# A change to a kernel

A Trainium2 kernel in Tile. Each change is traced through the code before it is run; then its result is given, and at the end why.

## The inputs

From the reference program:

~~~python
D_MODEL = 2048
BATCH = 1
SEQ = 512
DEPTH = 1
CHUNK = 64
N_META = 16
D_RWKV = 1024
RWKV_HEAD = 64
N_RWKV_HEADS = D_RWKV // RWKV_HEAD
D_DECAY_LORA = 64
D_AAA_LORA = 64
D_CONV = 1024
CONV_GROUP = 64
CONV_WIDTH = 3
RMS_EPS = 1e-6
LNX_EPS = 64e-5
RW_COLS = 4 * D_RWKV + D_DECAY_LORA + D_AAA_LORA
CV_COLS = 4 * D_CONV
IN_COLS = RW_COLS + CV_COLS
D_MIX = D_RWKV + D_CONV
kernel_name = "hymba_rwkv7_shortconv_block"
_drawn_inputs = setup_inputs
def setup_inputs(seed: int = 0) -> dict:
    key = jax.random.key(seed)
    ks = jax.random.split(key, 20)
    f32 = jnp.float32
    x = jax.random.normal(ks[0], (BATCH, SEQ, D_MODEL), f32)
    meta_tokens = jax.random.normal(ks[1], (N_META, D_MODEL), f32)
    norm_in_g = 1.0 + 0.05 * jax.random.normal(ks[2], (DEPTH, D_MODEL), f32)
    w_in = jax.random.normal(ks[3], (DEPTH, D_MODEL, IN_COLS), f32) * D_MODEL ** -0.5
    mu_shift = jax.random.uniform(ks[4], (DEPTH, RW_COLS), f32)
    w0 = jax.random.uniform(ks[5], (DEPTH, D_RWKV), f32, minval=-6.0, maxval=1.0)
    w_lora_up = jax.random.normal(ks[6], (DEPTH, D_DECAY_LORA, D_RWKV), f32) * D_DECAY_LORA ** -0.5
    a0 = 0.1 * jax.random.normal(ks[7], (DEPTH, D_RWKV), f32)
    a_lora_up = jax.random.normal(ks[8], (DEPTH, D_AAA_LORA, D_RWKV), f32) * D_AAA_LORA ** -0.5
    k_k = 0.85 + 0.05 * jax.random.normal(ks[9], (DEPTH, D_RWKV), f32)
    k_a = 1.0 + 0.05 * jax.random.normal(ks[10], (DEPTH, D_RWKV), f32)
    r_k = 0.1 * jax.random.normal(ks[11], (DEPTH, N_RWKV_HEADS, RWKV_HEAD), f32)
    lnx_g = 1.0 + 0.05 * jax.random.normal(ks[12], (DEPTH, D_RWKV), f32)
    lnx_b = 0.01 * jax.random.normal(ks[13], (DEPTH, D_RWKV), f32)
    conv_w = jax.random.normal(ks[14], (DEPTH, CONV_WIDTH, D_CONV), f32) * CONV_WIDTH ** -0.5
    w_out = jax.random.normal(ks[15], (DEPTH, D_MIX, D_MODEL), f32) * D_MIX ** -0.5
    norm_f_g = 1.0 + 0.05 * jax.random.normal(ks[16], (D_MODEL,), f32)
    return {"x": x, "meta_tokens": meta_tokens, "norm_in_g": norm_in_g, "w_in": w_in,
            "mu_shift": mu_shift, "w0": w0, "w_lora_up": w_lora_up, "a0": a0,
            "a_lora_up": a_lora_up, "k_k": k_k, "k_a": k_a, "r_k": r_k,
            "lnx_g": lnx_g, "lnx_b": lnx_b, "conv_w": conv_w, "w_out": w_out,
            "norm_f_g": norm_f_g}
def setup_inputs(seed=0):
    import zlib
    import numpy as np
    out = dict(_drawn_inputs(seed))
    spreads = {}
    factors = {'w_lora_up': 3.754,
     'a0': 5.063,
     'k_k': 12.272,
     'k_a': 3.761,
     'lnx_g': 3.981,
     'lnx_b': 28.445}
    for name, (base, spread) in spreads.items():
        noise = np.random.default_rng([zlib.crc32(name.encode()), seed]).standard_normal(out[name].shape)
        drawn = base * np.exp(spread * noise) if base else spread * noise
        out[name] = __import__('jax').numpy.asarray(drawn.astype(out[name].dtype))
    for name, factor in factors.items():
        out[name] = (out[name] * factor).astype(out[name].dtype)
    return out
~~~

## The kernel

This version passes the check below. Parts that the changes do not touch are left out, as marked.

~~~python
from contextlib import ExitStack, nullcontext
import numpy as np
import concourse.bass as bass
import concourse.tile as tile
from concourse import mybir
from concourse._compat import with_exitstack
F32 = mybir.dt.float32
F32R = mybir.dt.float32r
I32 = mybir.dt.int32
AF = mybir.ActivationFunctionType
ALU = mybir.AluOpType
AX = mybir.AxisListType
PSUM = bass.MemoryType.PSUM
DRAM = bass.MemoryType.DRAM
P = 128
DM = 2048
KT = DM // P
SEQ = 512
META = 16
L = SEQ + META
CH = 64
NCH = SEQ // CH + 1
LP = NCH * CH
NPAIR = 8
ALPHA = -0.3032653298563167
RMS_EPS = 1e-6
LNX_EPS = 64e-5
C_ID, C_GM, C_BM, C_ON = 0, 128, 384, 512
C_N = 513
V_NG, V_MU, V_W0, V_A0, V_KK, V_KA, V_LG, V_LB, V_RK, V_CW = 0, 16, 49, 57, 65, 73, 81, 89, 97, 105
V_N = 129
BLK = CH * 16 + 16
OPW = 6 * CH
O_A, O_B, O_R, O_X = (0, 128), (64, 192), 256, 320
SCR = NCH * 8 * BLK + 64
FW = dict(
# ... lines 37 to 39 left out
AHEAD, WEIGHTS = 6000, 3000
# ... lines 41 to 61 left out
LX = 576
OUT_SHIFT = 40
def shift_of(what, i, part):
    if what == "out":
        return OUT_SHIFT
    if what in ("B", "gc"):
        return 16
    return 32
@with_exitstack
def hymba_kernel(ctx: ExitStack, tc: tile.TileContext, xt, xtok, front, w_in, w_out, pv, lup, cst, msk, gf, out):
    nc = tc.nc
    ctx.enter_context(tc.manual_schedule(engines={mybir.EngineType.PE}))
    cp = ctx.enter_context(tc.tile_pool(name="cp", bufs=1))
    dp = ctx.enter_context(tc.tile_pool(name="dp", bufs=2, space=DRAM))
    wp = ctx.enter_context(tc.tile_pool(name="wp", bufs=3))
    pvt = cp.tile([P, V_N], F32, name="pvt")
    cs = cp.tile([P, C_N], F32, name="cs")
    mhalf = cp.tile([P, 8], F32, name="mhalf")
# ... lines 80 to 82 left out
    opd = [dp.tile([NCH * P * OPW], F32, tag=f"opd{j}", name=f"opd{j}", bufs=1) for j in range(NPAIR)]
    rbd = [dp.tile([P, SEQ], F32, tag=f"rbd{j}", name=f"rbd{j}", bufs=1) for j in range(NPAIR)]
    gated = [dp.tile([P, SEQ], F32, tag=f"gated{j}", name=f"gated{j}", bufs=1) for j in range(NPAIR)]
    vd = dp.tile([NCH * P * NPAIR * CH], F32, tag="vd", name="vd", bufs=1)
    bd = dp.tile([(NCH - 1) * P * NPAIR * P], F32, tag="bd", name="bd", bufs=1)
    yd = dp.tile([2 * NPAIR * CH, SEQ], F32, tag="yd", name="yd", bufs=1)
    mixd = {j: dp.tile([P, SEQ], F32, tag=f"mixd{j}", name=f"mixd{j}", bufs=1) for j in range(NPAIR, KT)}
    def col(off, i=0):
        return pvt[:, off + i : off + i + 1]
    def rsqrt(y, v):
        nc.gpsimd.tensor_tensor(out=y, in0=v, in1=mhalf[:, 0 : v.shape[1]], op=ALU.pow)
# ... lines 94 to 105 left out
    N_IN = len(stream)
# ... lines 107 to 109 left out
    def parts_of(kind, name):
        t = wp.tile([P, 2 * 512 + 64], F32R, tag="hl", name=name, bufs=6)
        o = shift_of(*kind)
        return t[:, o : o + 512], t[:, o + 512 : o + 1024]
    def kind_of(j):
        if j >= N_IN:
            return "out", 0, 0
        return plan[j % 4] + (j // 4 * 2,) if j < 8 else plan[j // 2] + (j % 2 * 2,)
    def split_w(q, rq, eng):
        what, i, half = kind_of(q // 2)
        hi, lo = parts_of((what, i, half + q % 2), f"w{q}")
        nc.scalar.copy(hi, rq)
        low[q] = eng.tensor_tensor(out=lo, in0=rq, in1=hi.bitcast(F32), op=ALU.subtract).ins
        quarters[q] = (hi, lo)
    def prefetch(upto):
        while state["next"] < min(upto, len(stream) if chain else N_IN):
            j = state["next"]
            raw = chain[j - N_IN] if j >= N_IN else wp.tile([P, 1024], F32, tag="raw", name=f"wr{j}", bufs=3)
            state["dma"] = nc.sync.dma_start(raw, stream[j]).ins
            with tc.high_priority(offset=WEIGHTS):
                for q in range(2):
                    split_w(2 * j + q, raw[:, q * 512 : (q + 1) * 512], nc.vector)
            state["next"] = j + 1
    keep = ctx.enter_context(tc.tile_pool(name="keep", bufs=1, side="right"))
    ph2 = ExitStack()
    cq = ph2.enter_context(tc.tile_pool(name="cq", bufs=1, side="right", reuse_waits="tile"))
    ph1 = ExitStack()
    xp = ph1.enter_context(tc.tile_pool(name="xp", bufs=1))
    xh = xp.tile([P, KT, LX], F32R, name="xh")
    xl = xp.tile([P, KT, LX], F32R, name="xl")
    rs = xp.tile([P, L], F32, name="rs")
    rst = xp.tile([P, 4], F32, name="rst")
    rsx = cq.tile([P, 2 * META], F32, name="rsx")
    la = cq.tile([P, 2, L], F32R, name="la")
    omm = xp.tile([P, 33], F32, name="omm")
    hv = xp.tile([P, 6, 8], F32, name="hv")
    hl = cp.tile([P, 2, 8], F32, name="hl")
    smask = cq.tile([P, NCH, CH], F32, name="smask")
    pm = ph1.enter_context(tc.tile_pool(name="pm", bufs=4, space=PSUM))
    pz = ph1.enter_context(tc.tile_pool(name="pz", bufs=2, space=PSUM))
    pi = ph1.enter_context(tc.tile_pool(name="pi", bufs=1, space=PSUM))
    scr_x = [dp.tile([SCR], F32, tag=f"sx{b}", name=f"sx{b}", bufs=1) for b in range(2)]
    tp = ph1.enter_context(tc.tile_pool(name="tp", bufs=1))
    def tr(name, dt=F32):
        return cq.tile([P, LP], dt, tag="tr", name=name, bufs=5)
    def tm(name):
        return tp.tile([P, LP], F32, tag="tm", name=name, bufs=3)
    warm = tp.tile([P, 1], F32, name="warm")
    nc.gpsimd.memset(warm, 0.0)
    cold = tp.tile([P, P], F32, tag="tm", name="cold", bufs=3)
    nc.vector.memset(cold, 0.0)
    pwarm = pi.tile([P, 512], F32, tag="ser", name="pwarm")
    for n in range(8):
        nc.tensor.matmul(pwarm[:, n % 4 * P : n % 4 * P + P], cold, cold, start=True, stop=True)
    accd = cq.tile([P, L], F32, tag="k", name="accd")
    raw = {}
    def view(tag, n):
        dims = {
            "v": [P, LP], "vs": [P, NCH, CH], "ar": [P, NCH, 2, CH], "bk": [P, NCH, 3, CH], "g": [P, SEQ],
            "r0": [P, SEQ], "xT0": [P, NCH, CH], "xT1": [P, NCH, CH], "e1": [P, NCH, CH + 1], "bt": [P, 2, NCH - 1, CH],
        }.get(tag, [P, 2, NCH, P])
        t = cq.tile(dims, F32, tag=tag, name=f"in_{tag}", bufs=2 if tag[0:2] == "xT" else 1)
        return bass.AP(tensor=t.tensor, offset=t.offset, ap=[list(t.ap[0]), [1, n]])
    def load_x(tag, a, n):
        t = view(tag, n * L)
        nc.sync.dma_start(t.rearrange("p (k l) -> p k l", k=n), xt[:, a : a + n, :])
        for k in range(n):
            raw[a + k] = t[:, k * L : (k + 1) * L]
    def split_x(kt, cols=slice(0, L)):
        gain = ng[:, kt : kt + 1]
        nc.scalar.activation(xh[:, kt, cols], raw[kt][:, cols], AF.Copy, scale=gain)
        return nc.vector.scalar_tensor_tensor(
            out=xl[:, kt, cols], in0=raw[kt][:, cols], scalar=gain, in1=xh[:, kt, cols].bitcast(F32),
            op0=ALU.mult, op1=ALU.subtract,
        ).ins
    def square_x(kt, first=False):
        sq = accd if first else tr(f"sqx{kt}")[:, 0:L]
        nc.scalar.activation(sq, raw[kt], AF.Square)
        if not first:
            nc.vector.tensor_tensor(out=accd, in0=accd, in1=sq, op=ALU.add)
    def load_w(n, tag):
        t = view(tag, 512)
        nc.sync.dma_start(t, stream[n][:, 512:1024])
        return t
    def split_piece(n, a, t):
        hi, lo = quarters[2 * n]
        cols = slice(a, a + t.shape[1])
        nc.scalar.copy(hi[:, cols], t)
        nc.vector.tensor_tensor(out=lo[:, cols], in0=t, in1=hi[:, cols].bitcast(F32), op=ALU.subtract)
# ... lines 199 to 278 left out
    FULL = ((0, 272), (272, L))
    TAIL = ((14, 272), (272, L))
    REAL = ((META, L),)
    HALF, EX = META + SEQ // 2, 2 * META
    WIDE = {"full": (L + EX, L, L + META + 2), "tail": (L + 4, L, L + 2)}
    def copy_meta():
        for o, x, a, b in ((0, xh, META - 2, META), (2, xl, META - 2, META), (4, xh, 0, META - 2), (META + 2, xl, 0, META - 2)):
            nc.scalar.copy(xh[:, :, L + o : L + o + b - a], x[:, :, a:b].bitcast(F32))
    def copy_scale():
        for o, a, b in ((0, META - 2, META), (2, META - 2, META), (4, 0, META - 2), (META + 2, 0, META - 2)):
            nc.scalar.copy(rsx[:, o : o + b - a], rs[:, a:b])
        nc.scalar.copy(rst, rsx[:, 0:4])
# ... lines 291 to 317 left out
    def banks(ranges, name, pool, tag):
        return [pool.tile([P, b - a], F32, tag=tag, name=f"ps_{name}_{r}") for r, (a, b) in enumerate(ranges)]
    def next_banks():
        what, i = plan[state["tile"] + 1]
        return [pm.tile([P, 512], F32, tag="main", name=f"ps_{what}{i}_{r}") for r in range(2)]
# ... lines 323 to 337 left out
    def scaled(ranges, ps, dst, base):
        if len(ranges) == 2 and ps[0].shape[1] == SEQ // 2:
            n = ps[1].shape[1] - SEQ // 2
            e = (tp if n == 4 else cq).tile([P, n], F32, tag=f"ex{n}", name="ex", bufs=2)
# ... lines 342 to 356 left out
    def shift_full(ps, m, name, dst):
        pr = tp.tile([P, L + 1], F32, tag="pr", name=f"pr_{name}", bufs=2)
        nc.gpsimd.memset(pr[:, 0:1], 0.0)
        scaled(FULL, ps, pr, -1)
        sh = tm(f"sh_{name}")[:, 0:L]
        nc.scalar.activation(sh, pr[:, 0:L], AF.Copy, scale=col(V_MU, m))
        for (a, b), d in dst:
            nc.vector.scalar_tensor_tensor(
                out=d, in0=pr[:, a + 1 : b + 1], scalar=omm[:, m : m + 1], in1=sh[:, a:b], op0=ALU.mult, op1=ALU.add
            )
    def shift_real(ps, m, name, dst):
        pr = tp.tile([P, L + 1], F32, tag="pr", name=f"pr_{name}", bufs=2)
        scaled(TAIL, ps, pr, 14)
        sh = tm(f"sh_{name}")[:, 0:SEQ]
        nc.scalar.activation(sh, pr[:, 1 : SEQ + 1], AF.Copy, scale=col(V_MU, m))
        nc.vector.scalar_tensor_tensor(
            out=dst, in0=pr[:, 2 : SEQ + 2], scalar=omm[:, m : m + 1], in1=sh, op0=ALU.mult, op1=ALU.add
        )
    def padded(t):
        return (((0, META), t[:, 0:META]), ((META, L), t[:, CH:LP]))
    def gate(g, name):
        th = tm(f"th_{name}")[:, 0:SEQ]
        nc.scalar.activation(th, g, AF.Tanh, scale=0.5)
        nc.vector.scalar_tensor_tensor(out=g, in0=th, scalar=1.0, in1=g, op0=ALU.add, op1=ALU.mult)
    def use_lora(ps):
        pre = tm("lora_pre")[:, 0:L]
        shift_full(ps, 32, "lora", (((0, L), pre),))
        th = tr("lora_th")[0:64, 0:L]
        al = tr("lora_al")[0:64, 0:L]
        nc.scalar.activation(th, pre[0:64], AF.Tanh)
        nc.vector.tensor_copy(al, pre[64:128])
        for j, t in enumerate((th, al)):
            nc.scalar.copy(la[0:64, j], t)
            nc.vector.tensor_tensor(out=la[64:128, j], in0=t, in1=la[0:64, j].bitcast(F32), op=ALU.subtract)
    got = {}
    def behind_of(what):
        return tc.issue_after(state.pop(what)) if what in state else nullcontext()
    def use(what, i, ps):
        if what == "lora":
            use_lora(ps)
        elif what in ("k", "v"):
            t = cq.tile([P, LP], F32, tag=what, name=f"{what}{i}")
# ... lines 399 to 401 left out
        elif what in ("r", "g"):
            t = cq.tile([P, SEQ], F32, tag=f"r{i % 2}" if what == "r" else "g", name=f"{what}{i}")
            shift_real(ps, tile_of[what] + i, f"{what}{i}", t)
            if what == "g":
                gate(t, f"r{i}")
                later(20000 if i % 2 else 8000, lambda: nc.sync.dma_start(gated[i], t))
            got[what, i] = t
        elif what == "C":
# ... lines 410 to 412 left out
        elif what == "h":
# ... lines 414 to 418 left out
            cv = tp.tile([P, SEQ], F32, tag="cw", name=f"cv{i}")
# ... lines 420 to 428 left out
        elif what == "B":
            b = tm(f"b{i}")[:, 0:SEQ] if i else tp.tile([P, SEQ], F32, tag="bg", name="b0")
            scaled(REAL, ps, b, META)
            got[what, i] = b
            if i:
                nc.gpsimd.tensor_tensor(out=got["h", i], in0=got["h", i], in1=b, op=ALU.mult)
        else:
            cv = got["h", i]
            g = tm(f"gc{i}")[:, 0:SEQ] if i < NPAIR - 1 else tp.tile([P, SEQ], F32, tag="bg", name=f"gc{i}")
            with behind_of("split"):
                scaled(REAL, ps, g, META)
            gate(g, f"c{i}")
            o = direct.get(8 + i, cv)
            nc.vector.scalar_tensor_tensor(out=o, in0=cv, scalar=0.5, in1=g, op0=ALU.mult, op1=ALU.mult)
            if o is cv:
                later(9000, lambda: nc.sync.dma_start(mixd[8 + i], cv), False)
        ready.add((what, i))
    ready = set()
    direct = {}
    def token_scale_sums():
        pss = pi.tile([P, 8], F32, tag="misc", name="pss")
        for j, (a, b) in enumerate(((0, 128), (128, 256), (256, 384), (384, 512), (512, L))):
            nc.tensor.matmul(pss[0 : b - a, j : j + 1], accd[:, a:b], cs[:, C_ON : C_ON + 1], start=True, stop=True)
        var = tp.tile([P, 3, 8], F32, tag="nv", name="var0")
        nc.gpsimd.memset(var[:, 0], 1.0)
        for a, b, n in ((0, 4, P), (4, 5, META)):
            nc.vector.tensor_scalar(
                out=var[:n, 0, a:b], in0=pss[:n, a:b], scalar1=1.0 / DM, scalar2=RMS_EPS, op0=ALU.mult, op1=ALU.add
            )
        rsqrt(var[:, 1], var[:, 0])
        yb = cq.tile([P, 5, P], F32, tag="gt0", name="yb")
        nc.gpsimd.tensor_copy(yb, var[:, 1, 0:5].unsqueeze(2).to_broadcast([P, 5, P]))
        return yb
    def token_scale(yb, part):
        prs = pi.tile([P, 512], F32, tag="misc", name="prs")
        if part == 0:
            for j in range(4):
                nc.tensor.transpose(prs[:, j * P : (j + 1) * P], yb[:, j], ident)
            nc.vector.tensor_copy(rs[:, 0:512], prs)
        else:
            nc.tensor.transpose(prs[:, 0:META], yb[0:META, 4], ident[0:META, 0:META])
            nc.vector.tensor_copy(rs[:, 512:L], prs[:, 0:META])
            copy_scale()
            copy_meta()
    def mains():
# ... lines 474 to 476 left out
        pd = [pi.tile([P, SEQ], F32, tag="ser", name="ps_B0")]
        four = ((pa, FULL), (pb, FULL), (pc, TAIL), (pd, REAL))
        for k in range(4):
            for n, (ps, rg) in enumerate(four):
                if k == n == 0:
                    hi, lo = quarters[0]
                    for ww, xx, first in ((hi, xh, True), (lo, xh, False), (hi, xl, False)):
                        for p, (a, b) in zip(ps, rg):
                            nc.tensor.matmul(p, ww[:, 0:P], xx[:, 0, a:b], start=first, stop=False)
                            yield (b - a) * 0.43
                    continue
# ... lines 488 to 519 left out
    clock = [0.0]
    def later(ns, fn, waits=True):
        pending.append((clock[0] + ns, fn, waits))
        pending.sort(key=lambda e: e[0])
    def run_pending(upto):
        while pending and pending[0][0] <= upto:
            fn = pending.pop(0)[1]
            with tc.issue_after(state["dma"]):
                fn()
    def flush():
        held = [e for e in pending if not e[2]]
        pending[:] = [e for e in pending if e[2]]
        run_pending(float("inf"))
        pending[:] = held
    def step():
        t = next(flow, None)
        if t is None:
            run_pending(float("inf"))
        else:
            clock[0] += t
            run_pending(clock[0])
        return t
    def fill(ns):
        while ns > 0:
            seen = len(ready)
            t = step()
            if t is None:
                return
            ns -= t
            if len(ready) > seen:
                ns += FW["evac"]
    def until(*key):
        while key not in ready:
            step()
    def low_rank(i, j, up, w0, name, pad):
# ... lines 555 to 557 left out
        for a, b in ((0, 272), (272, L)):
            z = pz.tile([P, b - a], F32, tag="tz", name=f"{name}_{a}")
            nc.tensor.matmul(z, hi[:, j], la[:, j, a:b], start=True, stop=False)
            nc.tensor.matmul(z, lo[:, j], la[:, j, a:b], start=False, stop=True)
            with tc.high_priority(offset=AHEAD):
# ... lines 563 to 565 left out
                else:
                    nc.scalar.activation(t[:, 5 * CH : LP], z, AF.Tanh, bias=w0, scale=0.5)
            fill(FW["lora"])
        return t
    def ahead():
        return tc.high_priority(offset=AHEAD)
    def c3(t):
        return t.rearrange("p (c s) -> p c s", s=CH)
    def lora_up(i):
        raw = cq.tile([P, 2, P], F32, tag="lur", name=f"lur{i}")
        hi = cq.tile([P, 2, P], F32R, tag="luh", name=f"luh{i}")
        lo = cq.tile([P, 2, P], F32R, tag="lul", name=f"lul{i}")
        nc.sync.dma_start(raw, lup[i])
        nc.scalar.copy(hi, raw)
        nc.vector.tensor_tensor(out=lo, in0=raw, in1=hi.bitcast(F32), op=ALU.subtract)
        return hi, lo
    heads = [(h, slice(64 * h, 64 * h + 64), slice(64 - 64 * h, 128 - 64 * h)) for h in range(2)]
    place = [(i % 2) * 4 + i // 2 for i in range(NPAIR)]
    dd = keep.tile([P, NCH, NPAIR], F32, name="dd")
    def spot(i, row, rows_n, c0, cn, step, o, n):
        d = opd[i]
        return bass.AP(
            tensor=d.tensor, offset=d.offset + (c0 * P + row) * OPW + o, ap=[[OPW, rows_n], [step * P * OPW, cn], [1, n]]
        )
    def stash(i, src, o, n, row=0, rows_n=P, c0=0, cn=NCH, step=1):
        nc.sync.dma_start(spot(i, row, rows_n, c0, cn, step, o, n), src)
    def behind(dst, src):
        with tc.issue_after(state["dma"]):
            nc.sync.dma_start(dst, src)
    def stash_later(ns, *a):
        later(ns, lambda: stash(*a))
    def second_level(z):
        return [t[:, 256:512].rearrange("p (q k s) -> p q k s", q=2, s=32) for t in z]
    def prepare(i):
# ... lines 600 to 602 left out
        ar = cq.tile([P, NCH, 2, CH], F32, tag="ar", name=f"ar{i}")
        bk = cq.tile([P, NCH, 3, CH], F32, tag="bk", name=f"bk{i}")
        e1 = cq.tile([P, NCH, CH + 1], F32, tag="e1", name=f"e1{i}")
        up = lora_up(i)
        fill(FW["start"] if i else 6700)
        tz = low_rank(i, 0, up, hv[:, 0, i : i + 1], f"tz{i}", -1.0)
        ta = low_rank(i, 1, up, hv[:, 1, i : i + 1], f"ta{i}", 0.0)
# ... lines 610 to 641 left out
        nc.scalar.activation(sq, k, AF.Square, scale=col(V_KK, i))
        fill(FW["gram_b" if p else "gram"] + FW["meta"].get(i, 0))
        late = state["step"] > 48
        early = None
        if not p and "levels" in state:
            assert late
            early = next_banks()
            state["out"] = state["levels"].pop(0)(second_level(early))
        gt = cq.tile([P, 2, NCH, P], F32, tag=f"gt{p}", name=f"gt{i}")
        nc.gpsimd.memset(gt[:, :, 0, META:P], 0.0)
        def gram(z, c, c0):
            for h, hs, ho in heads:
                nc.tensor.matmul(
                    z[h][:, c - c0],
                    bk[hs, c, h : h + 2, :].rearrange("p a s -> p (a s)"),
                    ar[hs, c].rearrange("p a s -> p (a s)"),
                    start=True, stop=True,
                )
# ... lines 660 to 685 left out
        def sums_of(z):
            return head_sums(z[0][:, 96 : 96 + NS], sq, NS), head_sums(z[1][:, 96 : 96 + P], r, P)
        def head_sums(z, x, n):
            for j in range(4):
                nc.tensor.matmul(
                    z[32 * j : 32 * j + 32], cs[:, C_BM + 48 : C_BM + 80], x[:, j * n : (j + 1) * n],
                    start=True, stop=True, tile_position=(0, 32 * j),
                )
            return z
        def masked(z, c0, c1):
            with ahead():
                for h in range(2):
                    nc.vector.tensor_tensor(
                        out=gt[:, h, c0:c1],
                        in0=z[h],
                        in1=gmask[:, h].unsqueeze(1).to_broadcast([P, c1 - c0, P]),
                        op=ALU.mult,
                    )
        NS = LP // 4
# ... lines 705 to 708 left out
        za = [pz.tile([P, 4, P], F32, tag="tz", name=f"g{i}_1_{h}") for h in range(2)]
        zc = [pi.tile([P, 4, P], F32, tag=("misc", "ser")[h], name=f"g{i}_5_{h}") for h in range(2)]
# ... lines 711 to 715 left out
        masked(zc, 5, 9)
        fill(FW["gram2"] - FW["meta"].get(i, 0) + FW["misc"])
        bt = cq.tile([P, 2, NCH - 1, CH], F32, tag="bt", name=f"bt{i}")
        for a in range(2):
            nc.vector.transpose(bt[:, a], bk[:, 0 : NCH - 1, a])
        sg = dp.tile([SCR], F32, tag="sg", name=f"sg{i}")
        sn = dp.tile([2 * LP], F32, tag="sn", name=f"sn{i}")
        sx = scr_x[i % 2]
        def rows(t, h):
            slots = ((0, 0, NCH),) if h == 0 else ((NCH, 1, NCH - 1), (2 * NCH - 1, 0, 1))
            return [
                (c, n, bass.AP(tensor=t.tensor, offset=t.offset + o * 4 * BLK, ap=[[CH, CH], [4 * BLK, n], [1, CH]]))
                for o, c, n in slots
            ]
        def blocks(t):
            return bass.AP(tensor=t.tensor, offset=t.offset, ap=[[BLK, 8 * NCH], [CH, 16], [1, 16]])
# ... lines 732 to 736 left out
        NB = 8 * NCH
        d = cq.tile([NB, 256], F32, tag="d", name=f"d{i}").rearrange("p (s t) -> p s t", t=16)
        stash_later(1500, i, ar[:, :, 1], O_R, CH)
        for h, hs, ho in heads:
# ... lines 741 to 743 left out
        nd = cq.tile([NB, 16], F32, tag="nd", name=f"nd{i}")
# ... lines 745 to 747 left out
        sb = dp.tile([32 * SEQ], F32, tag="sb", name=f"sb{i}")
        copies = bass.AP(tensor=sb.tensor, offset=sb.offset, ap=[[P, 4], [SEQ, 32], [1, P]])
        spread = bass.AP(tensor=sb.tensor, offset=sb.offset, ap=[[SEQ, 32], [0, 4], [1, SEQ]])
        later(1000, lambda: nc.sync.dma_start(copies, nb))
        later(5000, lambda: nc.sync.dma_start(r, spread))
        y = cq.tile([NB, 256], F32, tag="y", name=f"y{i}").rearrange("p (s t) -> p s t", t=16)
        nc.gpsimd.memset(y, 0.0)
# ... lines 755 to 759 left out
        tt = cq.tile([NB, 64], F32, tag="tt", name=f"tt{i}")
# ... lines 761 to 763 left out
        def sub(x, r0, c0, dims):
            return bass.AP(tensor=x.tensor, offset=x.offset + r0 * 16 + c0, ap=[list(x.ap[0])] + dims)
# ... lines 766 to 786 left out
        xT = cq.tile([P, NCH, CH], F32, tag=f"xT{p}", name=f"xT{i}", bufs=2)
        xo = cq.tile([P, 4, 32], F32, tag=f"xo{p}", name=f"xo{i}", bufs=2)
        e1_, e12, e2_, uq, yq = (
            cq.tile([P, n], F32, tag=f"e{t}", name=f"e{t}{i}") for t, n in (("11", 64), ("12", 256), ("22", 256), ("u", 64), ("y", 64))
        )
        yy = dp.tile([64 * 256], F32, tag="yy", name=f"yy{i}")
        def corners(t, o, n):
            return bass.AP(tensor=t.tensor, offset=t.offset + 4 * BLK + 16 + o, ap=[[2 * BLK, 32], [CH, n], [1, 16]])
        def load_corner():
            nc.sync.dma_start(e12[0:32].rearrange("p (s t) -> p s t", t=16), corners(sg, 0, 16))
        def put_small():
            nc.sync.dma_start(yy.rearrange("(p f) -> p f", f=256), yf[4:68])
        def put_diagonal():
            nc.sync.dma_start(blocks(sx), y)
        def load_parts():
            nc.sync.dma_start(e1_, bass.AP(tensor=yy.tensor, offset=yy.offset, ap=[[64, 4], [512, 32], [1, 64]]))
            nc.sync.dma_start(e2_, bass.AP(tensor=yy.tensor, offset=yy.offset + 256, ap=[[0, 4], [512, 32], [1, 256]]))
        def copy_parts():
            for q in range(1, 4):
                nc.scalar.copy(e12[32 * q : 32 * q + 32], e12[0:32])
        def product(a, b, o, q):
            pq = cq.tile([P, 512], F32, tag="pq", name=f"pq{i}").rearrange("p (i j k) -> p i j k", i=2, j=16)
            nc.vector.tensor_tensor(
                out=pq, in0=sub(a, 2 * q, 0, [[16, 2], [0, 16], [1, 16]]),
                in1=sub(b, 0, 0, [[0, 2], [1, 16], [16, 16]]), op=ALU.mult,
            )
            nc.vector.tensor_reduce(
                out=o[:, 32 * q : 32 * q + 32].rearrange("p (i j) -> p i j", i=2), in_=pq, op=ALU.add, axis=AX.X
            )
        def put_parts():
            for q in range(4):
                nc.gpsimd.dma_start(
                    corners(sx, 4 * q * CH, 4), yq[32 * q : 32 * q + 32].rearrange("p (s t) -> p s t", t=16)
                )
        def load_inverse():
            for h, hs, ho in heads:
                for c, n, t in rows(sx, h):
                    nc.sync.dma_start(xT[hs, c : c + n], t)
                nc.sync.dma_start(
                    xo[96 - 64 * h : 128 - 64 * h],
                    bass.AP(
                        tensor=sx.tensor, offset=sx.offset + (NCH * h or 1) * 4 * BLK + 32 * CH + 32,
                        ap=[[CH, 32], [8 * BLK, 4], [1, 32]],
                    ),
                )
        corner, inverse = (9500, {1: 17000, 3: 13800}.get(i, 10800)) if p else (21000, 20500)
        join, gap = ((inverse + 6000, 2200) if i < 4 else (14500, 700)) if p else (31500, 2500)
        later(corner, load_corner)
        later(corner + 4500, copy_parts)
        later(inverse, put_small)
        later(inverse + 2500, load_parts)
        later(inverse + 6000, put_diagonal)
        for n, (a, b, o) in enumerate(((e1_, e12, uq), (uq, e2_, yq))):
            for q in range(2):
                later(join + gap * (2 * n + q), lambda a=a, b=b, o=o, q=q: product(a, b, o, q))
        later(join + 4 * gap, put_parts)
        later(join + 4 * gap + (13000 if p else 5500), load_inverse)
        for h, hs, ho in heads:
            for b in range(2):
                for a in range(2):
                    later(9000 + 900 * (4 * h + 2 * b + a), lambda h=h, b=b, a=a: nc.sync.dma_start(
                        bass.AP(
                            tensor=bd.tensor,
                            offset=bd.offset + (h ^ a) * (NCH - 1) * CH * NPAIR * P + place[i] * P + 64 * h + 32 * b,
                            ap=[[NPAIR * P, 32], [32 * NPAIR * P, 2 * NCH - 2], [1, 32]],
                        ),
                        bt[64 * h + 32 * b : 64 * h + 32 * b + 32, a].rearrange("p c (t s) -> p (c t) s", s=32),
                    ))
        until("v", i)
        v = got["v", i]
        def bonus_rows():
            assert ("v", i + 1) not in ready
            with tc.issue_after(low[max(low)]):
                nc.vector.tensor_tensor(out=r, in0=r, in1=v[:, CH:LP], op=ALU.mult)
        wait = 12000 if p else 9500 if i else 10500
        later(wait, bonus_rows)
        later(wait + 12000, lambda: nc.sync.dma_start(rbd[i], r))
        fill(FW["v"])
        vs = cq.tile([P, NCH, CH], F32, tag="vs", name=f"vs{i}")
        nc.vector.transpose(vs.rearrange("p c s -> p (c s)"), v)
        for b in range(4):
            for t in range(2):
                later((16500 if p else 14000) + (1300 if p else 1000) * (2 * b + t), lambda b=b, t=t: nc.sync.dma_start(
                    bass.AP(
                        tensor=vd.tensor,
                        offset=vd.offset + (64 * (1 - b // 2) + 32 * t) * NPAIR * CH + place[i] * CH + 32 * (b % 2),
                        ap=[[NPAIR * CH, 32], [P * NPAIR * CH, NCH], [1, 32]],
                    ),
                    vs[32 * b : 32 * b + 32, :, 32 * t : 32 * t + 32],
                ))
        fill(FW["vt"])
        return dict(gt=gt, xT=xT, xo=xo, i=i)
    def invert(two):
        first = two[0]["i"]
        both = range(2)
        fill(FW["solve"] + FW["more"].get(first, 0) + FW["tr"] + FW["lev"])
        quads = [(h, slice(64 * h, 64 * h + 32), slice(64 * h + 32, 64 * h + 64)) for h in range(2)]
        other = [slice(96, 128), slice(32, 64)]
        xm = [cq.tile([P, NCH - 1, 32], F32, tag=f"xm{q}", name=f"xm{two[q]['i']}") for q in both]
        def turn():
            with ahead():
                for q in both:
                    nc.vector.transpose(xm[q], two[q]["xT"][:, 1:NCH, 0:32])
        fill(FW["cp"])
        if first < NPAIR - 2:
            fill(FW["tr"])
            later(6000, turn)
        else:
            turn()
            fill(FW["tr"])
        def level_a(z):
            for q in both:
                for k in range(4):
                    for e, c in ((0, 2 * k + 2), (1, 2 * k + 1)):
                        for h, lo, hi in quads:
                            nc.tensor.matmul(
                                z[e][other[h] if e else hi, q, k], two[q]["gt"][lo, h, c, 32:CH],
                                xm[q][lo, c - 1], start=True, stop=True,
                            )
            return lambda: take_a(z)
        def take_a(z):
            tm_[:] = [cq.tile([P, 2, 4, 32], F32, tag=f"tm{e}", name=f"tm{first}_{e}") for e in both]
            with ahead():
                for e in both:
                    for h, lo, hi in quads:
                        nc.scalar.copy(tm_[e][hi], z[e][hi])
        def level_b(z):
            for q in both:
                xT, xo = two[q]["xT"], two[q]["xo"]
                for k in range(4):
                    for h, lo, hi in quads:
                        nc.tensor.matmul(
                            z[0][lo, q, k], tm_[0][hi, q, k], xT[hi, 2 * k + 2, 32:CH], start=True, stop=True
                        )
                    for h, lo, hi in quads:
# ... lines 922 to 925 left out
        def take_b(z):
            with ahead():
                for q in both:
                    for e in both:
                        for h, lo, hi in quads:
                            nc.vector.tensor_copy(two[q]["xT"][lo, 2 - e : NCH : 2, 32:CH], z[e][lo, q])
            later(5500, put_inverse)
        def put_inverse():
            for t in two:
                if t["i"] % 2 == 0:
                    stash(t["i"], t["xT"], O_X, CH)
                else:
                    for h, hs, ho in heads:
                        stash(t["i"], t["xT"][hs], O_X, CH, 64 - 64 * h, 64)
        tm_ = []
        if first < NPAIR - 2:
            state["levels"] = [level_a, level_b]
            fill(2 * FW["lev"] - 3000 + FW["out"])
            return
        for level in (level_a, level_b):
            level([pz.tile([P, 2, 4, 32], F32, tag="tz", name=f"{level.__name__}{first}_{e}") for e in both])()
            fill(FW["lev"] if level is level_a else FW["begin"] - 5000)
    def load_chunk(ch, c, pairs, ops):
        def load(i):
            t = ch.tile([P, OPW], F32, tag=f"ct{i}", name=f"ct{i}_{c}", bufs=3 if i < 4 else 2)
            nc.sync.dma_start(t, spot(i, 0, P, c, 1, 1, 0, OPW))
            ops[c, i] = t
        return [lambda i=i: load(i) for i in pairs]
    def load_shared(ch, c, ops):
        n = CH * NPAIR * CH
        uv = ch.tile([P, 2, NPAIR, CH], F32, tag="uv", name=f"uv{c}", bufs=3)
        bw = ch.tile([P, NPAIR, 2, CH], F32, tag="bw", name=f"bw{c}", bufs=2) if c < NCH - 1 else None
        ops[c] = uv, bw
        def load_v(h):
            ho = heads[h][2]
            nc.sync.dma_start(
                uv[ho, h], vd[(2 * c + h) * n : (2 * c + h + 1) * n].rearrange("(s j d) -> s j d", j=NPAIR, d=CH)
            )
        def load_b(h):
            nc.sync.dma_start(
                bw[heads[h][1]].rearrange("p j h d -> p (j h d)"),
                bass.AP(
                    tensor=bd.tensor, offset=bd.offset + (h * (NCH - 1) + c) * CH * NPAIR * P,
                    ap=[[NPAIR * P, CH], [1, NPAIR * P]],
                ),
            )
        loads = [lambda h=h: load_v(h) for h in range(2)]
        return loads + ([lambda h=h: load_b(h) for h in range(2)] if bw is not None else [])
    def spaced(start, step, loads):
        for n, load in enumerate(loads):
            later(start + step * n, load)
    def recur(ch):
        ops = {}
        for c in range(2):
            for load in load_chunk(ch, c, range(NPAIR), ops) + load_shared(ch, c, ops):
                load()
            if c == 0:
                fill(5000)
        every = [(k, e, h) for k in range(4) for e in range(2) for h in range(2)]
        states = {}
# ... lines 986 to 1002 left out
        for c in range(NCH):
            last = c == NCH - 1
            uv, bw = ops[c]
            z = [pz.tile([P, 2, 4, CH], F32, tag="tz", name=f"rz{c}_{e}") for e in range(2)]
# ... lines 1007 to 1013 left out
            pn = ch.tile([P, 2, 4, CH], F32, tag="pn", name=f"pn{c}", bufs=2)
# ... lines 1015 to 1018 left out
            if c > 1:
                zy = [pi.tile([P, 4, CH], F32, tag=tag, name=f"zy{c}_{tag}") for tag in ("ser", "misc")]
                outputs(c - 1, zy)
            else:
                fill(FW["p"])
            for k, e, h in every:
                _, hs, ho = heads[h]
# ... lines 1026 to 1035 left out
            if zy:
                norm(ch, zy, c - 1)
            fill(FW["u"])
            if last:
                norm(ch, outputs(c, [z[e][:, 0] for e in range(2)]), c)
                fill(FW["s"] + FW["mid"])
                break
            for k, e, h in every:
# ... lines 1044 to 1048 left out
            st = ch.tile([P, NPAIR, CH], F32, tag="st", name=f"st{c}", bufs=2)
# ... lines 1050 to 1061 left out
            states[c + 1] = st
            fill(FW["s"] + FW["mid"] + (FW["p"] if c else 0))
    def norm(ch, zs, c):
        nv = ch.tile([P, 4, NPAIR], F32, tag="nv", name=f"nv{c}", bufs=2)
        yc = ch.tile([P, NPAIR, CH], F32, tag="yc", name=f"yc{c}", bufs=2)
        yt = ch.tile([P, NPAIR * CH], F32, tag="yt", name=f"yt{c}", bufs=2)
        def spread(j):
            return nv[:, j].unsqueeze(2).to_broadcast([P, NPAIR, CH])
# ... lines 1070 to 1082 left out
        nc.vector.transpose(yt, yc.rearrange("p j s -> p (j s)"))
        def put():
            for b in range(4):
                nc.sync.dma_start(
                    bass.AP(
                        tensor=yd.tensor,
                        offset=yd.offset + (b // 2) * NPAIR * CH * SEQ + (c - 1) * CH + 32 * (b % 2),
                        ap=[[SEQ, 32], [32 * SEQ, 2 * NPAIR], [1, 32]],
                    ),
                    yt[32 * b : 32 * b + 32].rearrange("p (t s) -> p t s", s=32),
                )
        later(10500, put)
    for i in range(0, NPAIR, 2):
        invert([prepare(i), prepare(i + 1)])
# ... lines 1097 to 1099 left out
    with tc.tile_pool(name="ch", bufs=1, side="right", reuse_waits="tile") as ch:
        recur(ch)
    pp = ctx.enter_context(tc.tile_pool(name="pp", bufs=1, side="right", reuse_waits="tile"))
    mix = [pp.tile([P, 4, SEQ], F32, tag=f"R{m}", name=f"mix{m}") for m in range(4)]
# ... lines 1104 to 1107 left out
    gp = pt.enter_context(tc.tile_pool(name="gp", bufs=1, side="right", reuse_waits="tile"))
    parts = {}
    HT = SEQ // 2
    T0, T1 = slice(0, HT), slice(HT, SEQ)
    def split_mix(j):
        n = HT if j < NPAIR else SEQ
        parts[j] = [pp.tile([P, n], F32R, name=f"m{a}{j}") for a in range(2)]
        mh, ml = parts[j]
        raw = mix[j // 4][:, j % 4]
        if j < NPAIR:
            rb = gp.tile([P, SEQ], F32, tag="rb", name=f"rb{j}", bufs=3)
            gg = gp.tile([P, SEQ], F32, tag="gg", name=f"gg{j}", bufs=3)
# ... lines 1120 to 1134 left out
    def quarter(k, tk, q):
        return mix[2 * k + q][:, :, tk]
    def sums(q):
        a11, a21, a12, a22 = quarter(0, T0, q), quarter(0, T1, q), quarter(1, T0, q), quarter(1, T1, q)
        nc.vector.tensor_tensor(out=a22, in0=a22, in1=a21, op=ALU.subtract)
        nc.vector.tensor_tensor(out=a21, in0=a11, in1=a21, op=ALU.subtract)
        nc.vector.scalar_tensor_tensor(out=a11, in0=a22, scalar=-1.0, in1=a11, op0=ALU.mult, op1=ALU.subtract)
        nc.vector.scalar_tensor_tensor(out=a12, in0=a11, scalar=-1.0, in1=a12, op0=ALU.mult, op1=ALU.subtract)
    for j in range(NPAIR, NPAIR + 4):
        split_mix(j)
        fill(FW["last"])
    run_pending(float("inf"))
    for j in range(NPAIR):
        split_mix(j)
        fill(FW["mix"])
    sums(0)
    pt.close()
    px = ctx.enter_context(tc.tile_pool(name="px", bufs=1, side="right", reuse_waits="tile"))
    def new_chain(half, g):
        return (px if g < 3 else pw).tile([P, 1024], F32, tag=f"X{g}", name=f"x{half}{g}")
# ... lines 1155 to 1164 left out
    pw = ctx.enter_context(tc.tile_pool(name="pw", bufs=1, reuse_waits="tile"))
    po = ctx.enter_context(tc.tile_pool(name="po", bufs=8, space=PSUM, reuse_waits="tile"))
    ssq = pw.tile([P, 4, 5], F32, name="ssq")
    fv = pw.tile([P, 4, 3], F32, name="fv")
    sform = {
        (f, q): [pw.tile([P, 4, HT], F32R, tag=f"{f}{q}{a}", name=f"{f}{q}{a}") for a in range(2)]
        for q in range(2) for f in forms
    }
    xa = [pw.tile([P, 1024], F32, name=f"xa{t}") for t in range(4)]
    def split_form(f, q):
        k, tk = forms[f]
        x = mix[k + q][:, :, tk]
        hi, lo = sform[f, q]
        nc.scalar.copy(hi, x)
        nc.vector.tensor_tensor(out=lo, in0=x, in1=hi.bitcast(F32), op=ALU.subtract)
    LEFT = {"M1": 0, "M2": T0, "M7": "S3", "Q6": "S5", "P5": "S1", "P4": T1, "M3": "S4"}
# ... lines 1181 to 1186 left out
    U = {unit: u for u, unit in enumerate(units)}
    right, straight, last_low = {}, {}, {}
    def left(prod, jj, part, s):
        w = LEFT[prod]
        tk = slice(s * P, (s + 1) * P)
        if isinstance(w, str):
            return sform[w, jj // 4][part][:, jj % 4, tk]
        if w == 0:
            return parts[jj][part][:, tk]
        return parts[NPAIR + jj][part][:, w][:, tk]
    def rows_of(half, k, col, g):
        return w_out[2 * half + col, 4 * k + g]
    def begin_chain(half, g):
        if half or g == 3:
            chain[g] = new_chain(half, g)
        nc.sync.dma_start(chain[g], rows_of(half, 0, 0, g))
    def request(half, k, col, g):
        t = wp.tile([P, 1024], F32, tag="raw", name=f"wo{half}{k}{col}{g}", bufs=3)
        state["dma"] = nc.sync.dma_start(t, rows_of(half, k, col, g)).ins
        straight[half, k, col, g] = t
    def add_by_transfer(half, k, col, g):
        nc.gpsimd.dma_start(chain[g], rows_of(half, k, col, g), accum_op=ALU.add)
    def add(t, *block):
        x, y = straight[block], t()
        nc.vector.tensor_tensor(out=y, in0=y, in1=x, op=ALU.add)
    def add_behind(t, *block):
        with tc.issue_after(last_low["M7", block[-1]]):
            add(t, *block)
# ... lines 1215 to 1228 left out
    def here(t, n):
        return xa[t][:, n * 512 : (n + 1) * 512] if n < 2 else xb[n - 2][:, t]
    def onto(t, n, ps, op):
        h = here(t, n)
        nc.vector.tensor_tensor(out=h, in0=h, in1=ps, op=op)
    def squares(t, n, part=None):
        o = slice(0, 512) if part is None else slice(256 * part, 256 * part + 256)
        sq = pw.tile([P, 512], F32, tag="sqj", name=f"sqj{n}_{t}_{part}")
        j = (0, 1, 3, 2)[n] + (part or 0)
        nc.scalar.activation(sq[:, o], here(t, n)[:, o], AF.Square, scale=DM**-0.5, accum_out=ssq[:, t, j : j + 1])
    def gain(t, n, eng, o=slice(0, 512)):
        h = here(t, n)[:, o]
        eng.tensor_tensor(out=h, in0=h, in1=gfb[:, n * 512 : (n + 1) * 512][:, o], op=ALU.mult)
    def product(unit, bank, s_):
        half, prod, g = unit
        for s in s_:
            for q in range(2):
                jj = 2 * g + q
                hi, lo = right[unit, q]
                for n, (m, w) in enumerate(((0, hi), (1, hi), (0, lo))):
                    nc.tensor.matmul(
                        bank[s], left(prod, jj, m, s), w, start=(jj == 0 and n == 0), stop=(jj == 7 and n == 2)
                    )
    shared = []
    def close(half, prod, z):
        n = 2 * half
        if prod == "M1":
            shared[:] = [pw.tile([P, 512], F32, tag=f"sh{s}", name=f"sh{half}{s}") for s in range(2)]
# ... lines 1257 to 1282 left out
    def at(u, fn, *args):
        calls.setdefault(max(u, -1), []).append((fn, args))
    def load_xa(t):
        behind(xa[t], xtok[t * P : (t + 1) * P, 0:1024])
    xb, gfs = [], []
    def load_xb(m):
        xb.append(pp.tile([P, 4, 512], F32, tag=f"R{2 + m}", name=f"xb{m}"))
        c = 1024 + 512 * m
        behind(xb[m], xtok[:, c : c + 512].rearrange("(t p) c -> p t c", p=P))
    def load_gain():
        gfs.append(pp.tile([P, 4, 512], F32, tag="R0", name="gfb").rearrange("p a b -> p (a b)"))
        behind(gfs[0], gf.partition_broadcast(P))
    def gain(t, n, eng, o=slice(0, 512)):
        h = here(t, n)[:, o]
        eng.tensor_tensor(out=h, in0=h, in1=gfs[0][:, n * 512 : (n + 1) * 512][:, o], op=ALU.mult)
    def split_home(g):
        f = ("S1", "S3", "S4", "S5")[g]
        tiles = [
            pw.tile([P, 4, HT], F32R, tag=f"{f}0{a}", name=f"home{g}{a}").rearrange("p a b -> p (a b)") for a in range(2)
        ]
        split_unit(
            (1, "M2", g), passing(1, 1, 0, g),
            [(tiles[0][:, 512 * q : 512 * q + 512], tiles[1][:, 512 * q : 512 * q + 512]) for q in range(2)],
        )
    def passing(*block):
        return lambda: straight[block]
    def chained(g):
        return lambda: chain[g]
# ... lines 1311 to 1349 left out
    def gains(g, ns):
        with tc.issue_after(last_low[g]):
            for n in ns:
                gain(n // 2, n % 2, nc.vector)
# ... lines 1354 to 1359 left out
    LATE = {"M1": 2, "M7": 2, "M3": 2, "Q6": 3}
    z = {}
    for u, unit in enumerate(units):
# ... lines 1363 to 1367 left out
        if g == 0:
            z[prod] = [po.tile([P, 512], F32, tag="o", name=f"{prod}{half}{s}") for s in range(2)]
        product(unit, z[prod], range(2))
        if g == 3:
            at(u + LATE.get(prod, 1), close, half, prod, z[prod])
    for u in sorted(calls):
        for fn, args in calls[u]:
            fn(*args)
    gfb = gfs[0]
    def row_part(t, n):
        w = fv[:, t, 0:1]
        nc.vector.tensor_reduce(out=w, in_=ssq[:, t, 0:n], op=ALU.add, axis=AX.X)
        nc.vector.tensor_scalar(out=w, in0=w, scalar1=RMS_EPS, scalar2=None, op0=ALU.add)
    scales = {}
    def row_scale(t, n, eng=nc.gpsimd):
        f = fv[:, t]
        w, v, r = f[:, 0:1], f[:, 1:2], f[:, 2:3]
        eng.tensor_scalar(out=v, in0=ssq[:, t, n : n + 1], scalar1=w, scalar2=None, op0=ALU.add)
        rsqrt(r, v)
        scales[t] = r
    def finish(t, ns):
        r = scales[t]
        o = out[t * P : (t + 1) * P]
        for n in ns:
            if n:
                x, a, b = here(t, n), 512 * n, 512 * n + 512
                nc.vector.scalar_tensor_tensor(out=x, in0=x, scalar=r, in1=gfb[:, a:b], op0=ALU.mult, op1=ALU.mult)
            else:
                x, a, b = xa[t], 0, 1024
                nc.scalar.activation(x, x, AF.Copy, scale=r)
            nc.sync.dma_start(o[:, a:b], x)
# ... lines 1399 to 1402 left out
        def scale(n, part, on_act=False):
            x = here(t, n)[:, part]
            if (n, part) == (2, R0):
                cols = slice(1024 + part.start, 1024 + part.stop)
                nc.vector.scalar_tensor_tensor(out=x, in0=x, scalar=r, in1=gfb[:, cols], op0=ALU.mult, op1=ALU.mult)
            elif on_act:
                nc.scalar.activation(x, x, AF.Copy, scale=r)
            else:
                nc.vector.tensor_scalar(out=x, in0=x, scalar1=r, scalar2=1.0, op0=ALU.mult, op1=ALU.mult)
        def send(n, part, eng):
            eng.dma_start(o[:, 512 * n + part.start : 512 * n + part.stop], here(t, n)[:, part])
# ... lines 1414 to 1424 left out
    with tc.manual_schedule(engines={mybir.EngineType.DVE, mybir.EngineType.Activation, mybir.EngineType.Pool}):
        end = po.tile([P, 512], F32, tag="o", name="end")
# ... lines 1427 to 1440 left out
        ends = [po.tile([P, 256], F32, tag="o", name=f"end{part}") for part in range(2)]
        for part in range(2):
# ... lines 1443 to 1451 left out
            if part:
                sq = pw.tile([P, 512], F32, tag="sqj", name="sq_end")
# ... lines 1454 to 1466 left out
def _layout(i):
# ... lines 1468 to 1477 left out
    def cols(a):
        return np.asarray(a).reshape(-1, P).T
    def swapped(a, first, last):
        a = np.array(cols(a))
        a[:, first:last] = np.roll(a[:, first:last], CH, 0)
        return a
    cw = np.asarray(i["conv_w"])[0]
# ... lines 1485 to 1493 left out
    lup = np.concatenate([lup, lup], 0).transpose(1, 0, 2, 3)
    first = [w[m, :, 0:512].reshape(P, 4, P) for m in (32, 8, 0, 33)]
    front = [pv[:, V_NG : V_NG + KT], first[0][:, 0], xt[:, 0]] + [t[:, 0] for t in first[1:]]
    front += [xt[:, 1]] + [t[:, 1] for t in first] + [t[:, 2:4].reshape(P, 256) for t in first] + [xt[:, 2], xt[:, 3]]
    front = np.concatenate(front, 1)
    cst, msk = _constants()
# ... lines 1500 to 1502 left out
def kernel(**inputs):
# ... lines 1504 to 1507 left out
    for name, a in _layout(inputs).items():
        a = np.ascontiguousarray(a)
        arrays[f"in_{name}_dram"] = a
        args.append(
            nc.dram_tensor(f"in_{name}_dram", a.shape, mybir.dt.from_np(a.dtype), kind="ExternalInput").ap()
        )
    args.append(nc.dram_tensor("out_0_dram", (SEQ, DM), F32, kind="ExternalOutput").ap())
# ... lines 1515 to 1519 left out
~~~

## The check

Each version is built for the chip and then run in the instruction-level simulator with its race detector on. The run must end, and the outputs must be finite and agree with the reference within bounds. A version can fail by a data race, a semaphore race, a deadlock, NaN or inf, wrong values, a read of memory that it has not written, or a refusal by the build. The simulator fills memory that was never written with NaN and refuses most reads of bytes that still belong to an earlier tile. Tile gives a tile its slot at its first write; tiles of one tag take their slots in the order in which the code first writes them, while other ready work may be reordered; a deadlock over slots is found when the kernel is built.

## Change 1, to the kernel above

~~~diff
--- before.py
+++ after.py
@@ -444,6 +444,7 @@
                 later(9000, lambda: nc.sync.dma_start(mixd[8 + i], cv), False)
         ready.add((what, i))
     ready = set()
+    loaded = set()
     direct = {}
     def token_scale_sums():
         pss = pi.tile([P, 8], F32, tag="misc", name="pss")
@@ -819,28 +820,32 @@
                     corners(sx, 4 * q * CH, 4), yq[32 * q : 32 * q + 32].rearrange("p (s t) -> p s t", t=16)
                 )
         def load_inverse():
+            loaded.add(i)
+            queue = nc.scalar if i in (5, 7) else nc.sync
             for h, hs, ho in heads:
                 for c, n, t in rows(sx, h):
-                    nc.sync.dma_start(xT[hs, c : c + n], t)
-                nc.sync.dma_start(
+                    queue.dma_start(xT[hs, c : c + n], t)
+                queue.dma_start(
                     xo[96 - 64 * h : 128 - 64 * h],
                     bass.AP(
                         tensor=sx.tensor, offset=sx.offset + (NCH * h or 1) * 4 * BLK + 32 * CH + 32,
                         ap=[[CH, 32], [8 * BLK, 4], [1, 32]],
                     ),
                 )
-        corner, inverse = (9500, {1: 17000, 3: 13800}.get(i, 10800)) if p else (21000, 20500)
-        join, gap = ((inverse + 6000, 2200) if i < 4 else (14500, 700)) if p else (31500, 2500)
+        corner, inverse, operands, join, gap, put, load = {
+            1: (9500, 17000, 19500, 23000, 2200, 35500, 44500), 3: (9500, 13800, 19300, 19800, 3500, 34000, 43500),
+            5: (8500, 10800, 13300, 13300, 700, 16800, 30000),
+        }.get(min(i, 5) if p else 0, (21000, 20500, 23000, 31500, 2500, 41500, 47000))
         later(corner, load_corner)
-        later(corner + 4500, copy_parts)
+        later(corner + 4000, copy_parts)
         later(inverse, put_small)
-        later(inverse + 2500, load_parts)
+        later(operands, load_parts)
         later(inverse + 6000, put_diagonal)
         for n, (a, b, o) in enumerate(((e1_, e12, uq), (uq, e2_, yq))):
             for q in range(2):
                 later(join + gap * (2 * n + q), lambda a=a, b=b, o=o, q=q: product(a, b, o, q))
-        later(join + 4 * gap, put_parts)
-        later(join + 4 * gap + (13000 if p else 5500), load_inverse)
+        later(put, put_parts)
+        later(load, load_inverse)
         for h, hs, ho in heads:
             for b in range(2):
                 for a in range(2):
@@ -884,6 +889,7 @@
         other = [slice(96, 128), slice(32, 64)]
         xm = [cq.tile([P, NCH - 1, 32], F32, tag=f"xm{q}", name=f"xm{two[q]['i']}") for q in both]
         def turn():
+            assert {first, first + 1} <= loaded
             with ahead():
                 for q in both:
                     nc.vector.transpose(xm[q], two[q]["xT"][:, 1:NCH, 0:32])
@@ -892,6 +898,7 @@
             fill(FW["tr"])
             later(6000, turn)
         else:
+            fill(3500)
             turn()
             fill(FW["tr"])
         def level_a(z):
~~~

### Trace

1. The diff, hunk by hunk.
 - Hunk 1: adds a Python set `loaded` beside `ready`. It touches no memory.
 - Hunk 2a: `load_inverse` records `i` and, for i = 5 and 7, issues its loads of `xT` and `xo` from `sx` on `nc.scalar` instead of `nc.sync`. The shapes do not change.
 - Hunk 2b: a table replaces the formulas for the host-side times of `load_corner`, `copy_parts`, `put_small`, `load_parts`, `put_diagonal`, the four `product` calls, `put_parts` and `load_inverse`. Tags involved: y, e11, e12, e22, eu, ey, pq, xT0, xT1, xo0, xo1; DRAM: `sg`, `yy`, `sx`.
 - Hunk 3: `turn` asserts that both pairs are in `loaded`.
 - Hunk 4: `fill(3500)` before the direct `turn()` of the last pair (first = 6).

2. Are the names in scope, and does the table pick the right row? `loaded` is a local of `hymba_kernel`, assigned before the loop that calls `prepare`, and `.add` mutates without rebinding. The line that sets `p` is left out; its printed uses (`gt{p}`, `xT{p}` beside `scr_x[i % 2]`) fit i % 2. `min(i, 5) if p else 0` gives 1, 3, 5, 5 for i = 1, 3, 5, 7, and 0 for even i. Key 0 is absent, so the default seven-tuple is taken. All rows have seven entries in the unpacked order.

3. Default row, before against after: corner 21000, put_small 20500, load_parts 23000, diagonal 26500, products 31500/34000/36500/39000, put 31500 + 4·2500 = 41500, load 41500 + 5500 = 47000. All equal the new ones. Only `copy_parts` moves, from 25500 to 25000; it still follows 21000 and precedes 31500.

4. Row i = 1: corner 9500, copy 13500, put_small 17000, load_parts 19500, diagonal 23000, products 23000/25200/27400/29600, put 35500, load 44500 (44800 before). Row i = 3: corner 9500, copy 13500, put_small 13800, load_parts 19300, diagonal 19800, products 19800/23300/26800/30300, put 34000, load 43500 (41600 before). In both, every reader is traced after its writer: `copy_parts` after `load_corner`, `load_parts` after `put_small`, products after both, `put_parts` after the last product, `load_inverse` last.

5. Rows i = 5, 7 contain ties: load_parts at 13300 with the first product at 13300, and `put_diagonal` at 10800 + 6000 = 16800 with `put_parts` at 16800. Could a tie reverse them? A reversed second tie would let the diagonal blocks, which cover whole 16-row strips at `blocks(sx)`, overwrite the corners. `pending.sort(key=lambda e: e[0])` is stable, and `clock[0]` does not move between these `later` calls, so equal sums stay in call order. The code calls `later(operands, load_parts)` before the products, and `later(inverse + 6000, put_diagonal)` before `later(put, put_parts)`. Products run at 13300, 14000, 14700, 15400; copy at 12500. The ties fall the right way.

6. Does anything order `put_diagonal` (sync), `put_parts` (Pool) and the ACT-queue loads on the device? The Trainium skill's DMA page says that no queue orders two DMAs and only the completion semaphore does. `sx`, `xT` and `xo` are pool tiles, so each access is tracked, and the ACT loads get their read-after-write waits on `put_diagonal` and `put_parts`. The same page lists ACT as an HWDGE issuer, so a plain DRAM to SBUF float32 copy with no cast is legal there. `rows` and the `xo` pattern take partitions from dim 0 on the SBUF side.

7. `run_pending` wraps each call in `tc.issue_after(state["dma"])`, an edge on that instruction's engine. `state["dma"]` is a sync DMA, so ACT DMAs get no such edge. What is lost is placement behind a weight load, not a data dependency. May the ACT stream stall on the wait for `put_parts`? It may, but `put_parts`, its products and their inputs are all traced earlier and depend on no later ACT instruction, so no cycle forms.

8. Single-slot tags: can i = 5 first write e12, eu or ey before i = 4's readers are traced? With T the moment of scheduling, i = 4 reads e12 last at T4 + 34000, e2_ and uq last at T4 + 39000, yq at T4 + 41500. i = 5 writes e12 at T5 + 8500 (needs T5 − T4 > 25500), e2_ at T5 + 13300 (needs 25700, unchanged from the passing code), uq at T5 + 13300 (25700), yq at T5 + 14700 (26800, formerly 25600). By the same count the passing code needed at most 25700, and the new need is 1100 more. Between T4 and T5 lie the rest of `prepare(4)` and most of `prepare(5)`. One full main tile is 16·3 passes over about 512 columns at 0.43 ns, roughly 10.6 µs. The 65 input tiles take near 690 µs, so several tiles fall to each prepare. An interval near 50 µs is likely; the FW values are left out. The same holds for 6 → 7.

9. The other neighbours: i = 1 puts at T1 + 35500, while i = 2 first writes yq at T2 + 36500 and e12 at T2 + 21000 (i = 1 reads e12 last at T1 + 25200), so any T2 > T1 closes all of them. For i = 3 the yq write at T3 + 26800 is later than before, which loosens the bound. `sx` of i = 5 is rewritten at T5 + 16800, two prepares after T3 + 43500.

10. Can `load_corner` at 8500 precede the writes of `sg`? The writes are on left-out lines. `d` is drawn from the same scratch and the solve follows it at trace time, ahead of these `later` calls as far as the printed order shows. No printed line delays an `sg` write to between 8500 and 9500.

11. The new assertion: does `turn` ever run before the loads? For first = 0, 4 and 6 each load time is unchanged or earlier by 300, and the passing code already needed the load traced before `turn` read `xT`. For first = 6 there is 3500 more fill. Only i = 3 is later, by 1900. Its turn comes after the v and vt fills, the solve, more, tr, lev, cp and tr fills, and then 6000. The exact sum is hidden, but i = 1 met 44800 with the same sequence, apart from the `FW["more"]` entry. This remains a margin question.

12. `fill(3500)` advances the flow by a third of a tile before the last levels. `put_inverse` stays 5500 after `take_b`, and the following fill is unchanged. Later consumers use `direct.get` and `ready`, which tolerate the shift as far as printed.

13. Forecast: the riskiest new access is the ACT-queue read of `sx` after the tied `put_diagonal` and `put_parts`. The stable sort and the tile dependencies close it. The remaining doubts are the hidden margins behind the assertion for i = 3 and the ey slot for i = 5. A pass is expected.

Verdict before the run: it passes the check (chance of passing: 84 in 100).

### Result

The version passed the check.

## Why change 1 passed

A near version read memory that it had not written, or went out of bounds:

~~~text
RuntimeError: Attempt to read data for sbuf tensor e125_5523 (id: 558) accessed memory that's potentially conflicting with
  - e124_4853 (line 791, id: 496)
~~~

From that version to this one:

~~~diff
--- before.py
+++ after.py
@@ -835,8 +835,8 @@
         corner, inverse, operands, join, gap, put, load = {
             1: (9500, 17000, 19500, 23000, 2200, 35500, 44500), 3: (9500, 13800, 19300, 19800, 3500, 34000, 43500),
-            5: (9500, 10800, 13300, 13300, 700, 16800, 26500),
+            5: (8500, 10800, 13300, 13300, 700, 16800, 30000),
         }.get(min(i, 5) if p else 0, (21000, 20500, 23000, 31500, 2500, 41500, 47000))
         later(corner, load_corner)
-        later(corner + 4500, copy_parts)
+        later(corner + 4000, copy_parts)
         later(inverse, put_small)
         later(operands, load_parts)
~~~

The fragile place is `copy_parts`, which fills partitions 32 to 127 of `e12` from `e12[0:32]`. The first two `product` calls read `e12` on all 128 partitions through `list(x.ap[0])`. The order in which `later` callbacks are traced decides who comes first, because Tile derives a wait from a writer already traced.

For i = 5 and 7 the passing version loads the corner at 8500, copies at 8500 + 4000 = 12500 and multiplies first at 13300. `copy_parts` is therefore traced before the reader.

The near version had 9500 + 4500 = 14000 for the copy, after the product at 13300. For i = 5 only `e12[0:32]` had been written then; the rest of the slot still held the previous tile. The message says exactly that: a read of `e125_5523` meets `e124_4853`. The old formulas were safe: copy at 14000, product at 14500.

The deciding rule comes from the code and the message: for most reads, a traced read of an SBUF tile needs an earlier traced write of the same bytes through that same tile. The near hunk also moves the load from 26500 to 30000, which does not touch `e12`.

On a chip. No chip run of this version is shown, and a pass in the simulator leaves that open.

The trace in hindsight. Step 5 holds the decisive numbers, copy 12500 before product 13300, but draws no conclusion; step 13 names a different risk.

Step 5, "cover whole 16-row strips", is false: `blocks` takes `[CH, 16], [1, 16]`, 16 of 64 columns, and `corners` starts 16 columns further, so a reversed tie would overwrite nothing.

Step 9, "any T2 > T1 closes all of them", is false: e12 is read at T1 + 25200 and written at T2 + 21000, needing 4200; e2_ is read at T1 + 29600 and written at T2 + 23000, needing 6600.

Steps 2, 8, 10 and 11 rested on left-out lines or estimated margins. The pass settles, for the simulator, the `ey` slot, the assertion for i = 3 and the ACT-queue loads.

To carry over. When a change retimes deferred callbacks, list for each tile every partial writer and the first full-width reader, and compare their times per row of the table, including a copy that fills the remaining partitions.
